# A change to a kernel

A Trainium2 kernel in raw Bass. Each change is traced through the code before it is run; then its result is given, and at the end why.

## The inputs

From the reference program:

~~~python
D_MODEL = 1024
BATCH = 1
SEQ = 128
DEPTH = 1
DEC_BATCH = 1
DEC_SEQ = 512
PAST_LEN = 256
GRID_W = 64
D_MIX = D_MODEL
D_RWKV = D_MIX // 2
D_CONV = D_MIX - D_RWKV
HEAD_DIM = 64
N_RWKV_HEADS = D_RWKV // HEAD_DIM
CONV_WIDTH = 31
LORA_W = 64
LORA_A = 64
LORA_G = 128
N_GROUPS = 4
N_EXP_PER_GROUP = 8
N_EXPERTS = N_GROUPS * N_EXP_PER_GROUP
TOP_K = 2
D_EXPERT = 256
N_MOD = 6
RMS_EPS = 1e-6
LN_EPS = 1e-5
GN_EPS = 64e-5
SHIFT_COLS = 3 * D_RWKV + LORA_W + LORA_A
IN_COLS = SHIFT_COLS + LORA_G + 2 * D_CONV
kernel_name = 'hymba_rwkv7_conformer_hmoe_diffusion_step'
~~~

The reference program's inputs, by name, type and shape:

~~~text
x_prompt: float32 [1, 128, 1024]
x_sample: float32 [1, 512, 1024]
state_rwkv: float32 [1, 1, 2, 8, 64, 64]
c: float32 [1, 1024]
c_ctx: float32 [1024]
ada_w: float32 [1, 1024, 6144]
ada_b: float32 [1, 6144]
norm1_g: float32 [1, 1024]
w_in: float32 [1, 1024, 2816]
tshift_mu: float32 [1, 2, 1664]
decay_w0: float32 [1, 2, 512]
decay_lora_b: float32 [1, 2, 64, 512]
iclr_a0: float32 [1, 2, 512]
iclr_lora_b: float32 [1, 2, 64, 512]
key_k: float32 [1, 2, 512]
key_a: float32 [1, 2, 512]
bonus_r_k: float32 [1, 2, 8, 64]
gate_lora_b: float32 [1, 128, 512]
gn_g: float32 [1, 512]
gn_b: float32 [1, 512]
conv_dw_w: float32 [1, 31, 512]
conv_dw_b: float32 [1, 512]
conv_ln_g: float32 [1, 512]
conv_ln_b: float32 [1, 512]
w_out: float32 [1, 1024, 1024]
norm2_g: float32 [1, 1024]
router_group_w: float32 [1, 1024, 4]
router_group_b: float32 [1, 4]
router_expert_w: float32 [1, 1024, 32]
router_expert_b: float32 [1, 32]
expert_w_gate: float32 [1, 32, 1024, 256]
expert_w_up: float32 [1, 32, 1024, 256]
expert_w_down: float32 [1, 32, 256, 1024]
final_norm_g: float32 [1024]
~~~

## The kernel

This version passes the check below. Parts that the changes do not touch are left out, as marked.

~~~python
from contextlib import ExitStack
import concourse.bass as bass
from concourse import mybir
F32 = mybir.dt.float32
I32 = mybir.dt.int32
U32 = mybir.dt.uint32
ALU = mybir.AluOpType
ACT = mybir.ActivationFunctionType
AX_X = mybir.AxisListType.X
P = 128
D = 1024
KD = D // P
# ... lines 13 to 40 left out
FIXED = NEXP - 3
NOV = 20
FIXED_EXPERTS = (0, 8, 16)
MISS = 1 << 20
SINGLES = [(2 + m, ((1 + m, P),)) for m in range(NHOT - 1)]
HOT = [(0, ((0, P),)), (1, ((0, P),)), (NHOT + 1, ((26, 32), (27, 32), (28, 32), (0, TAIL)))]
PAIRED = [(NHOT + 2 + m, ((a, 64), (b, 64))) for m, (a, b) in enumerate(((FIXED, 6), (7, 8), (9, 10)))]
QUADS = [(NHOT + 5 + m, tuple((k, 32) for k in ranks)) for m, ranks in enumerate(
    ((14, 18, 22), (11, 15, 19, 23), (12, 16, 20, 24), (13, 17, 21, 25)))]
NTILE = len(SINGLES) + len(HOT) + len(PAIRED) + len(QUADS) + 1
NSLOT = NTILE + NOV
ROWS = ([(NTILE - 1, ((FIXED + 1, 64), (FIXED + 2, 64))), PAIRED[0], SINGLES[0], QUADS[0]] + HOT
        + [SINGLES[1], QUADS[1], SINGLES[2], PAIRED[1], SINGLES[3], PAIRED[2], SINGLES[4], QUADS[2], QUADS[3]])
OVAT = 11
def ranks_of(n):
    return [k for k, _ in ROWS[n][1]]
CONSTS = [("ident", 128), ("headones", 128), ("ones", 128), ("gmask", 128), ("scanmask", 512),
# ... lines 58 to 69 left out
def slot_places(ranks):
    places, at = [], 0
    for k, w in ranks:
        stride = P // w
        places.append((k, w, at, stride, reversed_bits(at // w, stride.bit_length() - 1)))
        at += w
    return places
def room_of(k):
    return sum(w for _, ranks in ROWS for kk, w in ranks if kk == k)
def tail_shift():
    tile, ranks = HOT[2]
    _, w, _, stride, lane = slot_places(ranks)[3]
# ... lines 82 to 89 left out
    def announce(self, ins, sem, n):
        ins.then_inc(sem, 1)
        self.eng.wait_ge(sem, n)
def build(nc, ins, consts, pos, outs):
    ctx = ExitStack()
    with ctx:
# ... lines 96 to 99 left out
        ARENA = 53200
        arena = ctx.enter_context(nc.sbuf_tensor("arena", [P, ARENA], F32))
        psum = [ctx.enter_context(nc.psum_tensor(f"bank{i}", [P, 512], F32)) for i in range(8)]
        def view(off, *shape):
            n = 1
            for s in shape:
                n *= s
            v = arena[:, off:off + n]
            if len(shape) == 2:
                v = v.rearrange("p (a b) -> p a b", b=shape[1])
            if len(shape) == 3:
                v = v.rearrange("p (a b c) -> p a b c", b=shape[1], c=shape[2])
            return v
        class Region:
            def __init__(self, start, end=ARENA):
                self.at, self.end = start, end
            def take(self, *shape):
                n = 1
                for s in shape:
                    n *= s
                off = self.at
                self.at += n
                assert self.at <= self.end, (self.at, self.end)
                return view(off, *shape)
# ... lines 124 to 135 left out
        ident, headones, ones = const("ident"), const("headones"), const("ones")
        n1g = par[:, PAR["n1g"]:PAR["n1g"] + 8]
        regz = Region(keep.at)
        zbase = regz.at
# ... lines 140 to 147 left out
        XR, XK, SG, AV, CS, T0 = (regr.take(COLS) for _ in range(6))
# ... lines 149 to 163 left out
        PC = [regr.take(GC) for _ in range(2)]
# ... lines 165 to 177 left out
        NADA, NWIN = 3, 5
# ... lines 179 to 181 left out
        adaw = regf.take(NADA, KD * 512)
        adaw3 = view(zbase + 3 * PAIRS * ZT, KD * 512)
        adatmp = regf.take(2, 512)
        post = [rege.take(D // 2) for _ in range(TILES - 1)]
        post_same = rege.take(D // 2)
        gbuf = view(chain_at, T)
        sqr = view(chain_at, D)
        rows = view(chain_at + 2 * D, 4, P)
# ... lines 190 to 192 left out
        condP = view(set1_end, KD, 32)
        regh = Region(set1_at, set1_end)
        hT = regh.take(KD, T)
        wring = regh.take(NWIN, KD, P)
# ... lines 197 to 201 left out
        s_win = s_egu = [sem(f"w_in_or_gate_up_landed{b}") for b in range(NWIN)]
        EGU_FROM = [16 * len(range(b, 22, NWIN)) for b in range(NWIN)]
# ... lines 204 to 229 left out
        ZDONE = {tile: n + 1 for n, (_, tile) in enumerate(ZTILES)}
# ... lines 231 to 237 left out
        def ada_load(m):
# ... lines 239 to 241 left out
            b, w, _ = ada_buffer(m)
# ... lines 243 to 307 left out
        def act_front():
# ... lines 309 to 336 left out
            def turned(i):
                act.wait_ge(s_xT, i + 1)
                chain.announce(nc.scalar.activation(
                    hT[:, 0:4, i * P:(i + 1) * P], psum[4 + 2 * (i % 2)][:, :].rearrange("p (k t) -> p k t", t=P),
                    ACT.Copy), s_hTa, i + 1)
# ... lines 342 to 345 left out
            for i in range(TILES):
# ... lines 347 to 349 left out
                if i:
                    turned(i - 1)
            turned(TILES - 1)
            for part in range(2):
# ... lines 354 to 356 left out
                for k in (4 * part, 4 * part + 1):
                    for c, cols in enumerate((slice(0, P), slice(P, T))):
# ... lines 359 to 396 left out
        def dve_front():
# ... lines 398 to 418 left out
            def turned(i):
                dve.wait_ge(s_xT, i + 1)
                chain.announce(nc.vector.tensor_copy(
                    hT[:, 4:8, i * P:(i + 1) * P], psum[5 + 2 * (i % 2)][:, :].rearrange("p (k t) -> p k t", t=P)),
                    s_hTd, i + 1)
# ... lines 424 to 431 left out
            for i in range(TILES):
# ... lines 433 to 435 left out
                if i:
                    turned(i - 1)
            turned(TILES - 1)
# ... lines 439 to 445 left out
            for part in range(2):
                ks = slice(4 * part, 4 * part + 4)
# ... lines 448 to 458 left out
                for k in (4 * part + 2, 4 * part + 3):
                    for c, cols in enumerate((slice(0, P), slice(P, T))):
# ... lines 461 to 480 left out
        def ada_block(m):
# ... lines 482 to 486 left out
            w = w.rearrange("p (k n) -> p k n", k=KD)
            for k in range(KD):
# ... lines 489 to 523 left out
        def pe_front():
# ... lines 525 to 528 left out
            nc.tensor.transpose(psum[3][:, at:at + 16], crow[0:16, :], ident[0:16, 0:16]).then_inc(s_rowsT, 1)
            for i in range(TILES):
# ... lines 531 to 534 left out
                for k in range(KD):
                    mm = nc.tensor.transpose(psum[4 + 2 * (i % 2) + k // 4][:, (k % 4) * P:(k % 4 + 1) * P],
                                             xt[:, i, k * P:(k + 1) * P], ident)
                mm.then_inc(s_xT, 1)
                if i == 2:
                    pe.wait_ge(s_rows, ROWS_ALL)
                    pe.wait_ge(s_condT, 1)
                    nc.tensor.transpose(psum[3][:, 0:NPAR], parrow[0:NPAR, :], ident[0:NPAR, 0:NPAR])
                    nc.tensor.transpose(psum[3][:, NPAR:at], convrow[0:CW * 4, :], ident[0:CW * 4, 0:CW * 4]
# ... lines 544 to 549 left out
        wout = view(zbase, KD, D)
        gateb, gsig = view(zbase + 3 * PAIRS * ZT + ZT, DR), view(zbase + 3 * PAIRS * ZT + ZT + DR, T)
# ... lines 552 to 556 left out
        tok_in, pos_in = view(conv_at, D), view(conv_at + D, D)
# ... lines 558 to 570 left out
        def current(z, seg):
            d, _, off, n, _ = seg
            return z[:, off:off + n][:, ::-1] if d else z[:, off:off + n]
        def previous(z, seg):
            d, _, off, n, _ = seg
# ... lines 576 to 663 left out
        for _ev, _u, _ in order("pe"):
            for _use, _bank in USES.get(_ev, ()):
                FILLED[_u, _use] = len(FILLED) + 1
                READ[_u, _use] = 1 + sum(BANK[x] == _bank for _, x in READ)
# ... lines 668 to 693 left out
        def sp_mix():
            sp = nc.sync
            for ev, u, i in order("sp") + [("final", NU - 1, 0)]:
# ... lines 697 to 709 left out
                elif ev == "gram3":
# ... lines 711 to 713 left out
                    for b in range(4):
                        r = slice(16 * b, 16 * b + 16)
# ... lines 716 to 723 left out
                elif ev == "invstore":
# ... lines 725 to 734 left out
                    for b in range(4):
                        r = slice(16 * b, 16 * b + 16)
# ... lines 737 to 775 left out
        def act_mix(chain, events):
            act = nc.scalar
            for ev, u, i in events:
# ... lines 779 to 799 left out
                if ev in ("shift_r", "shift_k", "shift_v"):
                    m = ("shift_r", "shift_k", "shift_v").index(ev)
# ... lines 802 to 860 left out
                elif ev in ("pair_y", "pair_z"):
                    use = "p0" if ev == "pair_y" else "q0"
                    wait_filled(act, u, use)
                    for k in range(2):
                        r = slice(32 * k, 32 * k + 16)
# ... lines 866 to 911 left out
        def dve_mix(chain, events):
# ... lines 913 to 915 left out
            for ev, u, i in events:
# ... lines 917 to 958 left out
                elif ev in ("shift_r", "shift_k", "shift_v"):
                    m = ("shift_r", "shift_k", "shift_v").index(ev)
# ... lines 961 to 985 left out
                elif ev == "kn":
                    dve.wait_ge(s_exp, 3 * u + 3)
                    for s in segs:
                        c = slice(s[4], s[4] + s[3])
                        chain(nc.vector.scalar_tensor_tensor(KN[:, c], XK[:, c], pcol("kk", s[0], s[1]), T0[:, c],
                                                             ALU.mult, ALU.mult))
                elif ev == "kp0":
                    for h in range(2):
                        wait_read(dve, u, f"la{h}")
                    for s in segs:
                        c = slice(s[4], s[4] + s[3])
# ... lines 997 to 1023 left out
                elif ev == "rk":
                    for n, s in enumerate(segs):
                        c = slice(s[4], s[4] + s[3])
# ... lines 1027 to 1135 left out
        def pe_mix(events):
            pe = nc.tensor
            for ev, u, i in events:
# ... lines 1139 to 1146 left out
                if ev == "init":
                    pe.wait_ge(s_sl, 16 * 8)
                    for a in range(8):
                        mm = nc.tensor.transpose(psum[3][:, a * C:(a + 1) * C], SL[0:64, a], ident[0:64, 0:64])
                    mm.then_inc(s_slT, 1)
                elif ev in ("lora0", "lora1"):
# ... lines 1153 to 1161 left out
                    for s in part:
                        d, j, off, n, c0 = s
                        t0 = 0 if off == ZP else TP
                        for name, r in (("lw", slice(0, 64)), ("la", slice(64, 128))):
# ... lines 1166 to 1177 left out
                elif ev.startswith("gram"):
                    pe.wait_ge(s_ar, u + 1)
                    pe.wait_ge(s_bk, u + 1)
                    for q in (2 * int(ev[4:]),):
                        wait_free(pe, u, f"g{q}")
                        wait_free(pe, u, f"g{q + 1}")
                        for n in range(4):
                            gc_ = 2 * q + n
                            for h in range(2):
                                r = slice(64 * h, 64 * h + 64)
# ... lines 1188 to 1191 left out
                elif ev[:-1] in ("turn_bk", "turn_v"):
                    name = "t" if ev[:-1] == "turn_bk" else "v"
                    pe.wait_ge(s_bk if name == "t" else s_shiftD, (u + 1) * (1 if name == "t" else 3))
                    for q in (int(ev[-1]),):
                        wait_free(pe, u, f"{name}{q}")
                        for n in range(4):
                            g_ = 4 * q + n
                            src = BK[:, g_, :] if name == "t" else VP[:, g_ * C:g_ * C + P]
                            mm = nc.tensor.transpose(psum[BANK[f"{name}{q}"]][:, n * P:(n + 1) * P], src, ident)
# ... lines 1201 to 1213 left out
                elif ev in ("pair_y", "pair_z"):
# ... lines 1215 to 1219 left out
                    for n in range(32):
                        for k in range(2):
                            r = slice(32 * k, 32 * k + 16)
# ... lines 1223 to 1229 left out
                elif ev[:-1] in ("merge_y", "merge_z"):
                    wait_read(pe, u, "q0")
                    lo, hi = slice(0, 32), slice(32, 64)
                    for name in ({"merge_y": "y", "merge_z": "z"}[ev[:-1]],):
                        for h in (int(ev[-1]),):
# ... lines 1235 to 1239 left out
                            for n in range(16):
                                p_ = 16 * h + n
                                c = slice(32 * n, 32 * n + 32)
# ... lines 1243 to 1250 left out
                elif ev == "X":
# ... lines 1252 to 1261 left out
                    for k, gc_ in enumerate(chunks(u, i)):
                        for h in range(2):
                            r = slice(64 * h, 64 * h + 64)
# ... lines 1265 to 1276 left out
                elif ev == "S":
# ... lines 1278 to 1282 left out
                    for k, gc_ in enumerate(chunks(u, i)):
                        for h in range(2):
                            hc = slice(C * h, C * h + C)
# ... lines 1286 to 1288 left out
                elif ev == "Y":
# ... lines 1290 to 1293 left out
                    for part in range(2):
                        for k, gc_ in enumerate(chunks(u, i)):
                            for h in range(2):
                                r = slice(64 * h, 64 * h + 64)
# ... lines 1298 to 1306 left out
                elif ev == "final":
                    pe.wait_ge(s_ST, step_at(u, 1) + 2)
                    for a in range(8):
                        mm = nc.tensor.transpose(psum[6 + a // 4][0:64, (a % 4) * P:(a % 4 + 1) * P],
                                                 ST[:, 0, a, :], ident)
                    mm.then_inc(s_slT, 1)
        EXPERT = 3 * 2048
        NB = 5
        ebuf = [ARENA - (n + 1) * EXPERT for n in range(NB)]
        low = ebuf[4]
        regp = Region(wbase, low)
        LOADS = []
        for _n in range(NTILE):
            if _n == OVAT:
                LOADS.append("overflow")
            LOADS += [k for k in ranks_of(_n) if k not in LOADS]
        LAST_USE = {k: n for n in range(NTILE) for k in ranks_of(n)}
        OVTURN = LOADS.index("overflow")
        tab = regp.take(NSLOT, 4)
# ... lines 1326 to 1331 left out
        regs = Region(low, ebuf[2])
# ... lines 1333 to 1337 left out
        xtmp, xsq = view(xtmp_at, D), regs.take(D)
# ... lines 1339 to 1343 left out
        rwg, lgc = regs.take(2, KD * 36), regs.take(2, 36)
        rstd_p = regs.take(PAIRS, TP)
        lg, sel, cand, top8, low4 = regs.take(36), regs.take(32), regs.take(32), regs.take(8), regs.take(4)
        xT = view(zbase + 3 * PAIRS * ZT + ZT, KD, P)
        regx = Region(zbase + 3 * PAIRS * ZT + 8 * C, zbase + 3 * PAIRS * ZT + ZT)
        mcol, lgrow, gcol = regx.take(40), regx.take(72), regx.take(2, KD)
        mrow = view(zbase + 3 * PAIRS * ZT + ZT + DR + T, P)
        regl = Region(keep.at - 2 * DR, keep.at)
        rw_, rb = regl.take(KD, 36), regl.take(36)
# ... lines 1353 to 1355 left out
        slots, ovrows = dram("slots", [NSLOT * P, 4], I32), dram("overflow_weight_rows", [P * NOV, 1], I32)
# ... lines 1357 to 1373 left out
        def conv_tokens(i):
            at = 0 if i == 0 else P + 15 + (i - 1) * P
            return slice(at, at + P)
# ... lines 1377 to 1408 left out
        def landings(t):
            return sum(LOADS[n] != "overflow" for n in range(t % NB, t + 1, NB))
        def buffer_free(t, part):
            sp = nc.sync
            if t < NB:
                return
            if LOADS[t - NB] == "overflow":
                sp.wait_ge(s_gu, OVAT + 1)
            elif part < 2:
                sp.wait_ge(s_gu, LAST_USE[LOADS[t - NB]] + 1)
            else:
                sp.wait_ge(s_edown, LAST_USE[LOADS[t - NB]] + 1)
        def experts_load(turns):
            sp = nc.sync
            number = {}
            for parts in ((0, 1), (2,)):
                for t in turns:
                    k, b = LOADS[t], ebuf[t % NB]
# ... lines 1427 to 1429 left out
                    elif t not in number:
                        number[t] = sp.value_load(eid[0:1, k:k + 1].bitcast(I32), min_val=0, max_val=NEXP - 1)
                    for m in parts:
                        name = ("expert_w_gate", "expert_w_up", "expert_w_down")[m]
                        sp.dma_start(view(b + 2048 * m, 2048), ins[name][0, bass.ds(number[t], 1)].rearrange(
                            "o (p c) f -> p (o c f)", p=P)).then_inc((s_egu, s_edw)[m == 2][t % NB], 16)
        def load_groups():
            groups = []
            for t in range(NB, len(LOADS)):
# ... lines 1439 to 1442 left out
                behind = (LAST_USE.get(LOADS[n - NB]) for n in (last, t)) if last else (0, 1)
                first, second = behind
                if last and (first == second or LAST_USE[LOADS[last]] == LAST_USE[LOADS[t]] == NTILE - 1):
# ... lines 1446 to 1449 left out
        def pe_out():
# ... lines 1451 to 1471 left out
            def router_rows(step):
                if step == 0:
                    pe.wait_ge(s_s0, 2)
                    pe.wait_ge(s_rw, 16 * 7)
                    nc.tensor.transpose(psum[6][:, MCOL:MCOL + 40], mrow[0:40, :], ident[0:40, 0:40]).then_inc(s_rwsum, 1)
                elif step == 1:
                    pe.wait_ge(s_rwtaken, 1)
                    for c in range(2):
                        for k in range(KD):
                            mm = nc.tensor.matmul(psum[6][0:1, LROW + 36 * c:LROW + 36 * c + 36],
                                                  mcol[:, 16 * c + k:16 * c + k + 1],
                                                  rw_[:, k], start=(k == 0), stop=(k == KD - 1))
# ... lines 1484 to 1528 left out
            def turn(q):
                i = WTILES[q]
                for h, taken in ((0, s_xTa), (1, s_xTd)):
                    pe.wait_ge(s_x2, 2 * q + h + 1)
                    if q:
                        pe.wait_ge(taken, q)
                    else:
                        pe.wait_ge(s_mixa, 5)
                    for k in range(4):
                        mm = nc.tensor.transpose(psum[4 + h][:, k * P:(k + 1) * P],
                                                 x2[i][:, (4 * h + k) * P:(4 * h + k + 1) * P], ident)
                    mm.then_inc(s_xt2, 1)
            def logits(q):
# ... lines 1542 to 1547 left out
                for k in range(KD):
                    if k % 4 == 0:
                        pe.wait_ge((s_xTa, s_xTd)[k // 4], q + 1)
                    mm = nc.tensor.matmul(psum[6 + q % 2][:, 36 * i:36 * i + 36], xT[:, k], w[:, k],
                                          start=(k == 0), stop=(k == KD - 1))
                mm.then_inc(s_lg, 1)
            for q, i in enumerate(WTILES):
                if i == 0:
                    pe.wait_ge(s_mixa, 5)
                for n in range(2):
# ... lines 1558 to 1577 left out
                    if q == TILES - 1 and n == 0:
                        turn(q - 1)
                if 0 < q < TILES - 1:
                    turn(q - 1)
                    logits(q - 1)
            turn(TILES - 1)
            logits(TILES - 1)
        def dve_out(chain):
# ... lines 1586 to 1641 left out
            chain.announce(nc.vector.scalar_tensor_tensor(
                gcol, mcol[:, 0:32].rearrange("p (c m k) -> p c m k", m=2, k=KD)[:, :, 1], 1.0,
                mcol[:, 32:40].unsqueeze(1).broadcast_to([P, 2, KD]), ALU.add, ALU.mult), s_rwtaken, 1)
# ... lines 1645 to 1673 left out
            def residual(q, n):
# ... lines 1675 to 1677 left out
                o = slice(n * 512, n * 512 + 512)
# ... lines 1679 to 1716 left out
            def list_values():
                tok = const("lanes")[:, 0:TILES]
                for k in range(2):
                    at = slice(k * TILES, (k + 1) * TILES)
                    chain(nc.vector.tensor_scalar(vals[:, at, 0], tok, float(-MISS), None, ALU.add))
                    chain(nc.vector.tensor_scalar(vals[:, at, 1], tok, float(k * T - MISS), None, ALU.add))
# ... lines 1723 to 1725 left out
            for c in range(2):
                chain(nc.vector.tensor_tensor(rwg[:, c].rearrange("p (k e) -> p k e", e=36), rw_,
                                              gcol[:, c].unsqueeze(2).broadcast_to([P, KD, 36]), ALU.mult))
# ... lines 1729 to 1813 left out
        NLANE = 2 * TILES
        routing = Region(zbase + 6 * D + 512, wbase)
        key, gt, onehot, prod, diag = (routing.take(32), routing.take(32), routing.take(32), routing.take(3, 32),
                                       routing.take(3, 32))
        kc, rank, vec = routing.take(1), routing.take(1), routing.take(3)
        vrow = routing.take(3, 32)
        nti, ntf, ob, back = routing.take(32), routing.take(33), routing.take(32), routing.take(32)
        isov, slot = routing.take(TILES, 32), routing.take(TILES, 32)
        pick = routing.take(2, TILES, 32)
        where, lane_tile = routing.take(2, 2 * TILES), routing.take(2, 2 * TILES)
        t1, t2 = routing.take(TILES), routing.take(TILES)
        vals = routing.take(NLANE, 3)
        lane_hot = routing.take(NLANE, P)
# ... lines 1827 to 1833 stand in the diff
        NG = 4
        regm = Region(zbase, wbase)
        xe, xeT = regm.take(NG, D), regm.take(2, KD, P)
        hid, hidT = regm.take(2, 256), regm.take(2, 2, P)
        eo = regm.take(3, D)
        rtab = regm.take(5)
        last_at, last_hot = regm.take(1), regm.take(TILES, P)
        gain_step, gain_first, fgain = regm.take(D), sh2b[:, 1], sh2b[:, 0]
        tail, is_hot = regm.take(TILES, 32), regm.take(32)
        NSTAT = NTILE - 1
        OVP = (OVAT - 1) % 2
        LAST_BUFFERS = [LOADS.index(k) % NB for k in ranks_of(NSTAT)]
        spare = [b for b in range(NB) if b not in LAST_BUFFERS][0]
        assert spare in [LOADS.index(k) % NB for k in ranks_of(NSTAT - 1)]
        rege = Region(ebuf[spare], ebuf[spare] + EXPERT)
        ya, fsq = rege.take(TILES, D), rege.take(D)
        yb = [xe[:, i] for i in range(NG)] + [eo[:, 2]]
        EOL = NSTAT % 2
        s_edw = [sem(f"expert_down_landed{b}") for b in range(NB)]
# ... lines 1853 to 1859 left out
        s_tab, s_slotst = sem("slots_ready"), sem("slots_stored")
        s_first, s_rows0 = sem("first_tile_marks"), sem("first_tile_rows")
        s_lane = sem("lane_numbers_landed")
        s_gat = [sem(f"expert_rows_gathered{b}") for b in range(NG)]
        s_escat = [sem(f"expert_out_scattered{b}") for b in range(2)]
        s_fst = sem("final_stored")
        s_et, s_eTa, s_eTd = (sem(n) for n in (
            "expert_rows_turned", "xeT_low_ready", "xeT_high_ready"))
        s_gu, s_silu2, s_hid, s_ht, s_hT, s_edown, s_eod = (sem(n) for n in (
# ... lines 1869 to 1874 left out
        s_fg, s_xf, s_fout = sem("final_gains_landed"), sem("final_sum_ready"), sem("final_ready")
        from concourse.bass import IndirectOffsetOnAxis as At
        def dve_route(chain):
            dve = nc.vector
            e_ = slice(0, 32)
# ... lines 1880 to 1891 left out
            chain.announce(nc.vector.tensor_tensor(diag[e_], ident[e_, e_].unsqueeze(1).broadcast_to(v3),
                                                   vec[e_].unsqueeze(2).broadcast_to(v3), ALU.mult), s_pos, 2)
            dve.wait_ge(s_vec, 1)
            chain.announce(nc.vector.tensor_copy(eid[0:1].bitcast(I32), psum[0][0:1, 0:32]), s_ids, 1)
# ... lines 1896 to 1898 left out
            for j in range(2):
                chain(nc.vector.tensor_scalar(at0[:, :, j], in0[:, :, j], 2.0, float(j + 1), ALU.mult, ALU.add))
            chain(nc.vector.scalar_tensor_tensor(lane0, in0, float(CAP), at0, ALU.is_lt, ALU.mult))
# ... lines 1902 to 1906 left out
            for k in range(2):
                at, sl = slice(k * TILES, (k + 1) * TILES), [P, TILES, P]
                chain.announce(nc.vector.tensor_tensor(lane_hot[:, at], lane_at.unsqueeze(1).broadcast_to(sl),
                                                       mark0[:, at].unsqueeze(2).broadcast_to(sl), ALU.is_equal),
                               s_first, k + 1)
            chain(nc.vector.memset(ntf[:, 0:1], 0.0))
            chain(nc.vector.memset(tab, 0.0))
            dve.wait_ge(s_vec, 2)
            chain(nc.vector.tensor_copy(vrow, psum[2][:, 0:96].rearrange("p (v e) -> p v e", e=32)))
            base, room, over = (vrow[:, v] for v in range(3))
            chain(nc.vector.scalar_tensor_tensor(nti.bitcast(I32), counts, 127.0, room, ALU.add, ALU.subtract))
            chain(nc.vector.tensor_scalar(nti.bitcast(I32), nti.bitcast(I32), 7, None, ALU.arith_shift_right))
# ... lines 1919 to 1924 stand in the diff
            shift, more = tail_shift()
            chain(nc.vector.tensor_scalar(is_hot, room, float(P), None, ALU.is_gt))
            chain(nc.vector.tensor_tensor(past, in_expert, room.unsqueeze(1).broadcast_to(B5), ALU.subtract))
            chain(nc.vector.scalar_tensor_tensor(tail, past, float(-TAIL), is_hot.unsqueeze(1).broadcast_to(B5),
# ... lines 1929 to 1937 stand in the diff
            chain(nc.vector.tensor_tensor(slot, slot, isov, ALU.add))
            chain(nc.vector.tensor_tensor(slot, slot, past, ALU.add))
            chain(nc.vector.scalar_tensor_tensor(slot, tail, float(shift), slot, ALU.mult, ALU.add))
            chain(nc.vector.tensor_tensor(pick, oh, slot.unsqueeze(1).broadcast_to(four), ALU.mult))
            w0, w1 = where[:, 0].bitcast(I32), where[:, 1].bitcast(I32)
            chain(nc.vector.tensor_reduce(lane_tile[:, 0].rearrange("p (k i) -> p k i", i=TILES), pick, AX_X, ALU.add))
            chain(nc.vector.tensor_copy(w1, lane_tile[:, 0]))
            chain(nc.vector.tensor_scalar(w0, w1, 127, None, ALU.bitwise_and))
            chain(nc.vector.tensor_scalar(w1, w1, -128, None, ALU.bitwise_and))
            chain(nc.vector.tensor_copy(lane_tile, where.bitcast(I32)))
            dve.wait_ge(s_ge, 3)
            chain(nc.vector.tensor_reduce(t1, gexp, AX_X, ALU.add))
            chain(nc.vector.scalar_tensor_tensor(t2, t3, 1.0, t1, ALU.add, ALU.mult))
            chain(nc.vector.reciprocal(vals[:, 0:TILES, 2], t2))
            chain(nc.vector.tensor_tensor(vals[:, TILES:NLANE, 2], vals[:, 0:TILES, 2], t3, ALU.mult))
            for k in range(2):
                at = slice(k * TILES, (k + 1) * TILES)
                sl, st, sv = [P, TILES, P], [P, TILES, NSLOT], [P, TILES, 3, NSLOT]
                chain(nc.vector.tensor_tensor(lane_hot[:, at], lane_at.unsqueeze(1).broadcast_to(sl),
                                              lane_tile[:, 0, at].unsqueeze(2).broadcast_to(sl), ALU.is_equal))
                chain(nc.vector.tensor_tensor(tile_hot[:, at], const("slot_row").unsqueeze(1).broadcast_to(st),
# ... lines 1959 to 1964 stand in the diff
            chain(nc.vector.scalar_tensor_tensor(ova[e_], inc[e_], m_, ova[e_], ALU.is_gt, ALU.mult))
            chain(nc.vector.scalar_tensor_tensor(ovc[e_], const("lane_row")[e_, 0:32], float(-NEXP), ova[e_], ALU.add, ALU.mult))
            chain(nc.vector.tensor_reduce(oint[e_, 0:1], ovc[e_], AX_X, ALU.add))
# ... lines 1968 to 1973 stand in the diff
                                          float(MISS), None, ALU.add))
            chain(nc.vector.tensor_scalar(tab[:, :, 3], psum[3][:, 0:NSLOT], float(TP - MISS), None, ALU.is_ge))
            chain.announce(nc.vector.tensor_copy(tab[:, :, 2], psum[3][:, 2 * NSLOT:3 * NSLOT]), s_tab, 1)
            dve.wait_ge(s_tabsum, 2)
            chain.announce(nc.vector.scalar_tensor_tensor(ovid[:, 0:NOV].bitcast(I32), psum[7][:, 0:NOV], float(P),
                                                          const("lanes")[:, 0:1].broadcast_to([P, NOV]), ALU.mult, ALU.add),
                           s_ids, 2)
        def act_route(chain):
            act = nc.scalar
            act.wait_ge(s_wo, 2 * TILES)
            for n in range(NG):
                ins_ = nc.scalar.activation(xe[:, n], ones[:, 0:1].broadcast_to([P, D]), ACT.Copy, scale=0.0)
                if n < NG - 1:
                    chain(ins_)
            chain.announce(ins_, s_ge, 1)
# ... lines 1989 to 1994 stand in the diff
            nc.tensor.matmul(psum[4][:, 0:32], ones, total, start=True, stop=True)
            nc.tensor.matmul(psum[4][0:32, 32:34], total, ones[:, 0:2], start=True, stop=True).then_inc(s_cnt, 1)
            in_expert = psum[5][:, 0:32 * TILES]
            nc.tensor.matmul(in_expert, const("before"), both.rearrange("p i e -> p (i e)"), start=True, stop=False)
            nc.tensor.matmul(in_expert, ones, before_.rearrange("p i e -> p (i e)"),
                             start=False, stop=True).then_inc(s_cnt, 1)
            pe.wait_ge(s_pos, 1)
            nc.tensor.matmul(psum[0][0:2, 0:32], const("lanes")[0:32, 0:2], onehot[0:32],
                             start=True, stop=True).then_inc(s_vec, 1)
            pe.wait_ge(s_pos, 2)
            nc.tensor.matmul(psum[2][:, 0:96], ones[0:32, :], diag[0:32].rearrange("p v e -> p (v e)"),
                             start=True, stop=True).then_inc(s_vec, 1)
# ... lines 2007 to 2015 stand in the diff
                mm = nc.tensor.matmul(psum[3][:, 0:3 * NSLOT], lane_hot[:, n], tile_val[:, n].rearrange("p v s -> p (v s)"),
                                      start=(n == 0), stop=(n == NLANE - 1))
            mm.then_inc(s_tabsum, 1)
            pe.wait_ge(s_pos, 5)
            nc.tensor.matmul(psum[7][:, 0:NOV], ones[0:32, :], ovc[0:32, 0:NOV],
                             start=True, stop=True).then_inc(s_tabsum, 1)
        def gather(pool, n):
            if n >= NG:
                pool.wait_ge(s_et, n - NG + 1)
            pool.indirect_dma_start(out=xe[:, n % NG], out_offset=None, in_=h2d,
                                    in_offset=At(ap=(tab[:, ROWS[n][0], 0:1] if n else rows0).bitcast(U32), axis=0),
                                    bounds_check=T - 1, oob_is_err=False).then_inc(s_gat[n % NG], 16)
        def scatter(pool, n):
            pool.wait_ge(s_eod, n + 1)
            pool.indirect_dma_start(out=yexp, out_offset=At(ap=tab[:, ROWS[n][0], 1:2].bitcast(U32), axis=0),
                                    in_=eo[:, n % 2], in_offset=None,
                                    bounds_check=2 * T - 1, oob_is_err=False).then_inc(s_escat[n % 2], 16)
# ... lines 2033 to 2039 stand in the diff
            for n in range(1, NG - 1):
                gather(pool, n)
            pool.indirect_dma_start(out=yexp, out_offset=At(ap=tab[:, ROWS[NSTAT][0], 1:2].bitcast(U32), axis=0),
                                    in_=xe[:, NG - 1], in_offset=None,
                                    bounds_check=2 * T - 1, oob_is_err=False).then_inc(s_clear, 16)
            pool.wait_ge(s_clear, 16)
            for n in range(NSTAT):
                if n + NG - 1 < NTILE:
                    gather(pool, n + NG - 1)
                if n == OVAT - 2:
                    pool_overflow()
                scatter(pool, n)
        def overflow_rounds(engine):
            engine.wait_ge(s_ids, 2)
            return engine.value_load(ovid[0:1, 23:24].bitcast(I32), min_val=1, max_val=NOV)
        def slot_column(n):
            return slots.rearrange("(p a) b -> p a b", p=P)[:, bass.ds(n, 1), :]
        def weight_row(n):
            return ovrows.rearrange("(p a) b -> p a b", p=P)[:, bass.ds(n, 1), :]
        def pool_overflow():
# ... lines 2060 to 2062 left out
            buffer = ebuf[OVTURN % NB]
            pool.wait_ge(s_slotst, 32)
            with pool.Fori(0, rounds) as i:
                pool.wait_ge(s_clear, i * 16 + 16)
                pool.dma_start(rtab[:, 0:4].unsqueeze(1).bitcast(I32), slot_column(i + NTILE)).then_inc(s_rtab, 16)
                pool.dma_start(rtab[:, 4:5].unsqueeze(1).bitcast(I32), weight_row(i), allow_slow_non_contiguous=True).then_inc(s_rtab, 16)
# ... lines 2069 to 2073 left out
                pool.wait_ge(s_edown, LAST_USE[LOADS[OVTURN - NB]] + 1)
                for m, name in enumerate(("expert_w_gate", "expert_w_up", "expert_w_down")):
                    pool.indirect_dma_start(out=view(buffer + 2048 * m, 2048), out_offset=None,
# ... lines 2077 to 2089 left out
        def pe_overflow():
            pe = nc.tensor
            rounds = overflow_rounds(pe)
            gu, wd = wview(ebuf[OVTURN % NB])
            pe.wait_ge(s_eTa, OVAT + 1)
            pe.wait_ge(s_eTd, OVAT + 1)
            pe.wait_ge(s_eod, OVAT)
            with pe.Fori(0, rounds) as i:
                pe.wait_ge(s_ovin, i * 64 + 64)
                for c in range(KD):
                    mm = nc.tensor.transpose(psum[c // 4][:, (c % 4) * P:(c % 4 + 1) * P], eo[:, 2, c::KD], ident)
# ... lines 2101 to 2103 left out
                for c in range(KD):
                    mm = nc.tensor.matmul(psum[2 + OVP][:, :], xeT[:, OVP, c], gu[:, :, c, :], start=(c == 0), stop=(c == KD - 1))
                mm.then_inc(s_ovpe, 1)
                pe.wait_ge(s_ovdve, i * 4 + 2)
                for c in range(2):
                    mm = nc.tensor.transpose(psum[4][:, c * P:(c + 1) * P], hid[:, OVP, c::2], ident)
# ... lines 2110 to 2116 left out
        def act_overflow():
            act = nc.scalar
            rounds = overflow_rounds(act)
            act.wait_ge(s_gu, OVAT)
            with act.Fori(0, rounds) as i:
                act.wait_ge(s_ovpe, i * 4 + 1)
                nc.scalar.activation(xeT[:, OVP, 0:4], psum[0][:, :].rearrange("p (k t) -> p k t", t=P),
                                     ACT.Copy).then_inc(s_ovact, 1)
                act.wait_ge(s_ovpe, i * 4 + 2)
                nc.scalar.activation(hid[:, OVP], psum[2 + OVP][:, 0:256], ACT.Silu).then_inc(s_ovact, 1)
        def dve_overflow():
            dve = nc.vector
            rounds = overflow_rounds(dve)
            dve.wait_ge(s_gu, OVAT)
            with dve.Fori(0, rounds) as i:
                dve.wait_ge(s_ovpe, i * 4 + 1)
                nc.vector.tensor_copy(xeT[:, OVP, 4:8], psum[1][:, :].rearrange("p (k t) -> p k t", t=P)).then_inc(s_ovdve, 1)
                dve.wait_ge(s_rtab, i * 32 + 32)
                nc.vector.scalar_tensor_tensor(eo[:, 2], gain_step, rtab[:, 3:4], gain_first, ALU.mult, ALU.add
                                               ).then_inc(s_gain, 1)
                dve.wait_ge(s_ovact, i * 2 + 2)
                nc.vector.tensor_tensor(hid[:, OVP], hid[:, OVP], psum[2 + OVP][:, 256:512], ALU.mult).then_inc(s_ovdve, 1)
                dve.wait_ge(s_ovpe, i * 4 + 3)
                nc.vector.tensor_copy(hidT[:, OVP], psum[4][:, 0:256].rearrange("p (k t) -> p k t", t=P)).then_inc(s_ovdve, 1)
                dve.wait_ge(s_gain, i + 1)
                dve.wait_ge(s_ovpe, i * 4 + 4)
                nc.vector.scalar_tensor_tensor(eo[:, 2, 0:512], psum[5][:, :], rtab[:, 2:3], eo[:, 2, 0:512],
                                               ALU.mult, ALU.mult)
# ... lines 2145 to 2180 stand in the diff
                    pe.wait_ge(s_hT, n)
                for c in range(2):
                    mm = nc.tensor.transpose(psum[4][:, c * P:(c + 1) * P], hid[:, n % 2, c::2], ident)
                mm.then_inc(s_ht, 1)
                pe.wait_ge(s_hT, n + 1)
                if n:
                    pe.wait_ge(s_eod, n)
                for t in map(LOADS.index, ranks_of(n)):
                    pe.wait_ge(s_edw[t % NB], 16 * landings(t))
                for h in range(2):
                    for c in range(2):
                        for r, b in column_tiles(n):
                            _, wd = wview(b)
# ... lines 2194 to 2207 stand in the diff
                act.wait_ge(s_et, n + 1)
                if n >= 2:
                    act.wait_ge(s_gu, n - 1)
# ... lines 2211 to 2223 stand in the diff
                if n + 1 < NTILE:
                    turned(n + 1)
        def dve_experts(chain):
            dve = nc.vector
            def turned(n):
                dve.wait_ge(s_et, n + 1)
                if n >= 2:
                    dve.wait_ge(s_gu, n - 1)
                chain.announce(nc.vector.tensor_copy(xeT[:, n % 2, 4:8], psum[1][:, :].rearrange("p (k t) -> p k t", t=P)),
                             s_eTd, n + 1)
            def gains(n):
# ... lines 2235 to 2239 left out
                chain(nc.vector.scalar_tensor_tensor(eo[:, n % 2], gain_step, tab[:, ROWS[n][0], 3:4], gain_first,
                                                     ALU.mult, ALU.add))
            def out(n):
                dve.wait_ge(s_edown, n + 1)
                w = tab[:, ROWS[n][0], 2:3]
                chain(nc.vector.scalar_tensor_tensor(eo[:, n % 2, 0:512], psum[5][:, :], w, eo[:, n % 2, 0:512],
                                                     ALU.mult, ALU.mult))
                chain.announce(nc.vector.scalar_tensor_tensor(eo[:, n % 2, 512:1024], psum[6][:, :], w, eo[:, n % 2, 512:1024],
                                                            ALU.mult, ALU.mult), s_eod, n + 1)
            def last_marks():
                chain(nc.vector.tensor_copy(last_at, tab[:, ROWS[NSTAT][0], 0:1].bitcast(I32)))
                for i in range(TILES):
# ... lines 2252 to 2264 stand in the diff
                if n + 1 < NTILE:
                    turned(n + 1)
                gains(n)
                out(n)
                if n == 2:
                    last_marks()
        def tok_dst(i):
            return outs["y_prompt"][0] if i == 0 else outs["y_sample"][0, (i - 1) * P:i * P, :]
        def sp_end():
            sp = nc.sync
            rounds = overflow_rounds(sp)
            sp.wait_ge(s_edown, NSTAT)
            sp.wait_ge(s_et, NTILE)
# ... lines 2278 to 2290 left out
        def pe_end():
            pe = nc.tensor
            def second(i):
# ... lines 2294 to 2296 left out
                for h in range(2):
                    nc.tensor.matmul(sum_bank(i, h)[:, :], ident, yb[i][:, 512 * h:512 * h + 512], start=True, stop=False)
# ... lines 2299 to 2305 left out
            pe.wait_ge(s_hT, NTILE)
            pe.wait_ge(s_hid, NTILE)
            second(0)
            pe.wait_ge(s_eod, NTILE)
# ... lines 2310 to 2345 left out
        def _(sp):
# ... lines 2347 to 2357 left out
            for t in range(len(FIXED_EXPERTS), NB):
# ... lines 2359 to 2363 left out
        def _(act):
# ... lines 2365 to 2370 left out
        def _(dve):
# ... lines 2372 to 2379 left out
        def _(pool):
# ... lines 2381 to 2386 left out
        def _(pe):
# ... lines 2388 to 2393 left out
def _constants():
# ... lines 2395 to 2397 left out
    c["ident"] = np.eye(P)
# ... lines 2399 to 2411 left out
    for tile, ranks in reversed(ROWS):
        for k, w, _, stride, lane in slot_places(ranks):
# ... lines 2414 to 2417 left out
            first[2, k] = P * NTILE - first[0, k]
    first[2, 0] -= tail_shift()[0]
    own = np.zeros(P)
    for at, e in enumerate(FIXED_EXPERTS):
# ... lines 2422 to 2427 left out
    return np.concatenate([c[n] for n, _ in CONSTS], 1).astype(np.float32)
# ... lines 2429 to 2446 left out
def kernel(**inputs):
# ... lines 2448 to 2461 left out
    return tuple(results[f"out_{name}"] for name, _ in _OUTS)
~~~

## The check

Each version is built for the chip and then run in the instruction-level simulator with its race detector on. The run must end, and the outputs must be finite and agree with the reference within bounds. A version can fail by a data race, a semaphore race, a deadlock, NaN or inf, wrong values, a read of memory that it has not written, or a refusal by the build. The simulator fills memory that was never written with NaN and refuses most reads of bytes that still belong to an earlier tile. The race detector takes semaphore waits and drains, with what follows from them, as order. Queue order serves between TensorE's matmuls and transposes, except in the row-tile case below; on another engine it does not order a compute instruction's write after an earlier compute instruction's read, whatever the distance. It also counts as data races, when nothing orders them, two engines on one PSUM bank and 32-partition quadrant, reads included; two matmuls from different row tiles of one tiling mode into one bank and quadrant; and two Pool instructions in which different Q7 cores both read or both write the same 16 partitions, the cores being counted from each operand's start partition. A wait on an engine's compute instruction covers its earlier compute instructions. Most reads of SBUF or PSUM bytes last written under another tensor's name are refused, padding included.

## Change 1, to the kernel above

~~~diff
--- before.py
+++ after.py
@@ -1827,7 +1827,7 @@
         tile_hot = routing.take(NLANE, NSLOT)
         tile_val = routing.take(NLANE, 3, NSLOT)
         inc, ova, ovc, oint = routing.take(32), routing.take(32), routing.take(32), routing.take(2)
-        rows0 = routing.take(1)
+        rows0, row_form = routing.take(1), routing.take(P)
         lane_at = routing.take(P)
         past, less, stride_less = pick[:, 0], pick[:, 1], ova
         PAIR0 = slice(FIXED_EXPERTS[1], FIXED_EXPERTS[2] + 1, FIXED_EXPERTS[2] - FIXED_EXPERTS[1])
@@ -1919,6 +1919,8 @@
             chain(nc.vector.tensor_scalar(ntf[:, 1:33], nti.bitcast(I32), 0.0, None, ALU.max))
             chain(nc.vector.tensor_tensor_scan(ob, const("ones")[:, 0:32], ntf[:, 0:32], 0.0, ALU.mult, ALU.add))
             chain(nc.vector.scalar_tensor_tensor(back, ob, float(P), over, ALU.mult, ALU.add))
+            dve.wait_ge(s_rows0, 1)
+            chain.announce(nc.vector.tensor_copy(row_form[0:2], psum[1][0:2, 0:P]), s_rows0, 2)
             chain(nc.vector.tensor_scalar(stride_less, room, 32.0, 2.0, ALU.is_le, ALU.mult))
             chain(nc.vector.scalar_tensor_tensor(stride_less, room, 64.0, stride_less, ALU.is_le, ALU.add))
             B5, four = [P, TILES, 32], [P, 2, TILES, 32]
@@ -1929,9 +1931,9 @@
                                                  ALU.is_ge, ALU.mult))
             chain(nc.vector.scalar_tensor_tensor(less, tail, float(more), stride_less.unsqueeze(1).broadcast_to(B5),
                                                  ALU.mult, ALU.add))
-            dve.wait_ge(s_rows0, 1)
-            chain.announce(nc.vector.tensor_scalar(rows0.bitcast(I32), psum[1][:, 0:1], float(MISS), None, ALU.add),
-                           s_rows0, 2)
+            dve.wait_ge(s_rows0, 3)
+            chain.announce(nc.vector.tensor_scalar(rows0.bitcast(I32), psum[6][:, 0:1], float(MISS), None, ALU.add),
+                           s_rows0, 4)
             chain(nc.vector.tensor_tensor(slot, past, base.unsqueeze(1).broadcast_to(B5), ALU.add))
             chain(nc.vector.scalar_tensor_tensor(isov, past, 0.0, back.unsqueeze(1).broadcast_to(B5), ALU.is_ge, ALU.mult))
             chain(nc.vector.scalar_tensor_tensor(past, past, 0.0, less, ALU.min, ALU.mult))
@@ -1959,6 +1961,8 @@
                                               lane_tile[:, 1, at].unsqueeze(2).broadcast_to(st), ALU.is_equal))
                 chain.announce(nc.vector.tensor_tensor(tile_val[:, at], tile_hot[:, at].unsqueeze(2).broadcast_to(sv),
                                                        vals[:, at].unsqueeze(3).broadcast_to(sv), ALU.mult), s_pos, 2 + k + 1)
+            dve.wait_ge(s_et, 1)
+            chain.announce(nc.vector.tensor_copy(xeT[:, 0, 4:8], psum[1][:, :].rearrange("p (k t) -> p k t", t=P)), s_eTd, 1)
             m_ = const("lanes")[e_, 0:1]
             chain(nc.vector.tensor_tensor(inc[e_], ob[e_], ntf[e_, 1:33], ALU.add))
             chain(nc.vector.tensor_scalar(ova[e_], ob[e_], m_, None, ALU.is_le))
@@ -1968,6 +1972,8 @@
             chain(nc.vector.tensor_scalar(oint[e_, 1:2], oint[e_, 0:1], float(NEXP), None, ALU.add))
             chain.announce(nc.vector.tensor_scalar(ovc[e_, 0:NOV], ident[e_, 0:NOV], oint[e_, 1:2], None, ALU.mult), s_pos, 5)
             chain(nc.vector.tensor_scalar(ovid[0:1, 23:24].bitcast(I32), inc[0:1, 31:32], 1.0, None, ALU.max))
+            dve.wait_ge(s_silu2, 1)
+            chain.announce(nc.vector.tensor_tensor(hid[:, 0], hid[:, 0], psum[2][:, 256:512], ALU.mult), s_hid, 1)
             dve.wait_ge(s_tabsum, 1)
             ti = tab.bitcast(I32)
             chain(nc.vector.tensor_scalar(ti[:, :, 0:2], psum[3][:, 0:2 * NSLOT].rearrange("p (v s) -> p s v", v=2),
@@ -1989,6 +1995,36 @@
             act.wait_ge(s_mx, TILES)
             chain.announce(nc.scalar.activation(gexp, gexp, ACT.Exp), s_ge, 2)
             chain.announce(nc.scalar.activation(t3, t3, ACT.Exp), s_ge, 3)
+        def wview(b):
+            gu = view(b, 4096).rearrange("p (m c f) -> p m c f", m=2, c=KD)
+            return gu, view(b + 4096, 2, D)
+        def column_tiles(n):
+            return [(slice(at, at + w), ebuf[LOADS.index(k) % NB]) for k, w, at, _, _ in slot_places(ROWS[n][1])]
+        def turn(n):
+            pe = nc.tensor
+            pe.wait_ge(s_gat[n % NG], 16 * (n // NG + 1))
+            if n:
+                pe.wait_ge(s_eTa, n)
+                pe.wait_ge(s_eTd, n)
+            for c in range(KD):
+                mm = nc.tensor.transpose(psum[c // 4][:, (c % 4) * P:(c % 4 + 1) * P], xe[:, n % NG, c::KD], ident)
+            mm.then_inc(s_et, 1)
+        def gate_up(n):
+            pe = nc.tensor
+            pe.wait_ge(s_eTa, n + 1)
+            pe.wait_ge(s_eTd, n + 1)
+            for t in map(LOADS.index, ranks_of(n)):
+                pe.wait_ge(s_egu[t % NB], EGU_FROM[t % NB] + 32 * landings(t))
+            if n == 1:
+                pe.wait_ge(s_tab, 1)
+            if n >= 2:
+                pe.wait_ge(s_hid, n - 1)
+            for c in range(KD):
+                for r, b in column_tiles(n):
+                    gu, _ = wview(b)
+                    mm = nc.tensor.matmul(psum[2 + n % 2][r, :], xeT[:, n % 2, c, r], gu[:, :, c, :],
+                                          start=(c == 0), stop=(c == KD - 1))
+            mm.then_inc(s_gu, 1)
         def pe_route():
             pe = nc.tensor
             pe.wait_ge(s_oh, TILES)
@@ -2007,9 +2043,13 @@
             for n in range(NLANE):
                 if n % TILES == 0:
                     pe.wait_ge(s_first, n // TILES + 1)
-                mm = nc.tensor.matmul(psum[1][:, 0:2], lane_hot[:, n], vals[:, n, 0:2],
+                mm = nc.tensor.matmul(psum[1][0:2, 0:P], vals[:, n, 0:2], lane_hot[:, n],
                                       start=(n == 0), stop=(n == NLANE - 1))
             mm.then_inc(s_rows0, 1)
+            pe.wait_ge(s_rows0, 2)
+            nc.tensor.transpose(psum[6][:, 0:2], row_form[0:2], ident[0:2, 0:2]).then_inc(s_rows0, 1)
+            turn(0)
+            gate_up(0)
             for n in range(NLANE):
                 if n % TILES == 0:
                     pe.wait_ge(s_pos, 2 + n // TILES + 1)
@@ -2033,7 +2073,7 @@
         def pool_experts(chain):
             pool = nc.gpsimd
             pool.wait_ge(s_ge, 1)
-            pool.wait_ge(s_rows0, 2)
+            pool.wait_ge(s_rows0, 4)
             pool.wait_ge(s_h2st, 16 * TILES)
             gather(pool, 0)
             pool.wait_ge(s_tab, 1)
@@ -2145,36 +2185,8 @@
                 nc.vector.scalar_tensor_tensor(eo[:, 2, 512:1024], psum[6][:, :], rtab[:, 2:3], eo[:, 2, 512:1024],
                                                ALU.mult, ALU.mult).then_inc(s_ovdve, 1)
                 dve.wait_ge(s_ovdve, i * 4 + 4)
-        def wview(b):
-            gu = view(b, 4096).rearrange("p (m c f) -> p m c f", m=2, c=KD)
-            return gu, view(b + 4096, 2, D)
-        def column_tiles(n):
-            return [(slice(at, at + w), ebuf[LOADS.index(k) % NB]) for k, w, at, _, _ in slot_places(ROWS[n][1])]
         def pe_experts():
             pe = nc.tensor
-            def turn(n):
-                pe.wait_ge(s_gat[n % NG], 16 * (n // NG + 1))
-                if n:
-                    pe.wait_ge(s_eTa, n)
-                    pe.wait_ge(s_eTd, n)
-                for c in range(KD):
-                    mm = nc.tensor.transpose(psum[c // 4][:, (c % 4) * P:(c % 4 + 1) * P], xe[:, n % NG, c::KD], ident)
-                mm.then_inc(s_et, 1)
-            def gate_up(n):
-                pe.wait_ge(s_eTa, n + 1)
-                pe.wait_ge(s_eTd, n + 1)
-                for t in map(LOADS.index, ranks_of(n)):
-                    pe.wait_ge(s_egu[t % NB], EGU_FROM[t % NB] + 32 * landings(t))
-                if n == 1:
-                    pe.wait_ge(s_tab, 1)
-                if n >= 2:
-                    pe.wait_ge(s_hid, n - 1)
-                for c in range(KD):
-                    for r, b in column_tiles(n):
-                        gu, _ = wview(b)
-                        mm = nc.tensor.matmul(psum[2 + n % 2][r, :], xeT[:, n % 2, c, r], gu[:, :, c, :],
-                                              start=(c == 0), stop=(c == KD - 1))
-                mm.then_inc(s_gu, 1)
             def down(n):
                 pe.wait_ge(s_hid, n + 1)
                 if n:
@@ -2194,14 +2206,16 @@
                             mm = nc.tensor.matmul(psum[5 + h][r, :], hidT[:, n % 2, c, r], wd[:, c, h * 512:(h + 1) * 512],
                                                   start=(c == 0), stop=(c == 1))
                 mm.then_inc(s_edown, 1)
-            turn(0)
             for n in range(NTILE):
                 if n == OVAT:
                     pe_overflow()
-                gate_up(n)
-                if n + 1 < NTILE:
-                    turn(n + 1)
+                if n:
+                    gate_up(n)
+                    if n + 1 < NTILE:
+                        turn(n + 1)
                 down(n)
+                if n == 0:
+                    turn(1)
         def act_experts(chain):
             act = nc.scalar
             def turned(n):
@@ -2211,13 +2225,14 @@
                 chain.announce(nc.scalar.activation(xeT[:, n % 2, 0:4], psum[0][:, :].rearrange("p (k t) -> p k t", t=P),
                                                   ACT.Copy), s_eTa, n + 1)
             turned(0)
-            act.wait_ge(s_tab, 1)
-            act.dma_start(slots.rearrange("(p a) b -> p a b", p=P), tab.bitcast(I32)).then_inc(s_slotst, 16)
             for n in range(NTILE):
                 if n == OVAT:
                     act_overflow()
                 act.wait_ge(s_gu, n + 1)
                 chain.announce(nc.scalar.activation(hid[:, n % 2], psum[2 + n % 2][:, 0:256], ACT.Silu), s_silu2, n + 1)
+                if n == 0:
+                    act.wait_ge(s_tab, 1)
+                    act.dma_start(slots.rearrange("(p a) b -> p a b", p=P), tab.bitcast(I32)).then_inc(s_slotst, 16)
                 if n == 0:
                     act.wait_ge(s_ids, 2)
                     act.dma_start(ovrows.rearrange("(p a) b -> p a b", p=P), ovid[:, 0:NOV].unsqueeze(2).bitcast(I32)).then_inc(s_slotst, 16)
@@ -2252,13 +2267,13 @@
                     chain(nc.vector.tensor_scalar(last_hot[:, i], const("lane_row"), float(P * i), last_at,
                                                   ALU.add, ALU.is_equal))
             dve.wait_ge(s_tab, 1)
-            turned(0)
             for n in range(NTILE):
                 if n == OVAT:
                     dve_overflow()
-                dve.wait_ge(s_silu2, n + 1)
-                chain.announce(nc.vector.tensor_tensor(hid[:, n % 2], hid[:, n % 2], psum[2 + n % 2][:, 256:512],
-                                                     ALU.mult), s_hid, n + 1)
+                if n:
+                    dve.wait_ge(s_silu2, n + 1)
+                    chain.announce(nc.vector.tensor_tensor(hid[:, n % 2], hid[:, n % 2], psum[2 + n % 2][:, 256:512],
+                                                         ALU.mult), s_hid, n + 1)
                 dve.wait_ge(s_ht, n + 1)
                 chain.announce(nc.vector.tensor_copy(hidT[:, n % 2], psum[4][:, 0:256].rearrange("p (k t) -> p k t", t=P)),
                              s_hT, n + 1)
~~~

### Trace

1. The diff, hunk by hunk.
 - Scratch: `row_form = routing.take(P)` is placed between `rows0` and `lane_at`, so `lane_at` moves up 128 floats.
 - `dve_route`: copies `psum[1][0:2, 0:P]` to `row_form` (`s_rows0` 2). `rows0` now comes from `psum[6][:, 0:1]` (wait 3, announce 4).
 - `dve_route`: adds the `xeT[:, 0, 4:8]` copy (waits `s_et` 1, announces `s_eTd` 1) and the `hid[:, 0]` product (waits `s_silu2` 1, announces `s_hid` 1).
 - `wview`, `column_tiles`, `turn` and `gate_up` move ahead of `pe_route`.
 - `pe_route`: operands are swapped into `psum[1][0:2, 0:P]`, then come a transpose to `psum[6]`, `turn(0)` and `gate_up(0)`.
 - `pool_experts`: waits for `s_rows0` 4.
 - `pe_experts`: n = 0 keeps only `down(0)`, then `turn(1)`.
 - `act_experts`: the `slots` store goes after the first Silu.
 - `dve_experts`: `turned(0)` and the product for n = 0 go away.

2. Are the swapped operands right? Before, the output was [lane, v] = sum over tokens of `lane_hot` times `vals`. With `vals[:, n, 0:2]` stationary (K=128, M=2) and `lane_hot[:, n]` moving (N=128), the output is [v, lane] on partitions 0 and 1. `row_form[0:2]` is [2,128] and `ident[0:2, 0:2]` is [2,2], so the transpose gives [128,2], and column 0 is v = 0. The values are integers near -2^20 plus zeros, so the extra trip does not alter them. All 128 columns of `psum[1][0:2]` are written before the copy. The values are right.

3. `s_rows0`: PE 1, DVE 2 (after wait 1), PE 3 (after wait 2), DVE 4 (after wait 3). No two increments are open together. Pool waits for 4, which covers the write of `rows0`. No semaphore race.

4. Banks.
 - `psum[6]` last held logits for q = 4; `pe.wait_ge(s_oh, TILES)` opens `pe_route`. The exact reader is left out, but that wait is the one under which the routing starts.
 - `turn(0)` writes `psum[0]` and `psum[1]`. DVE read `psum[0]` for `eid` (`s_ids` 1) and `psum[1]` for `row_form`, both at or before `s_rows0` 2, for which PE waited.
 - `gate_up(0)` writes `psum[2]`. Its `vrow` read on DVE precedes the `row_form` copy, so the same wait covers it.
 - The table sum uses `psum[3]`; `gate_up(1)` writes it only after `s_tab` 1.
 - `down(0)` writes `psum[6]` after `s_hT` 1, later on DVE than the `rows0` read.
 - ACT reads `psum[2][:, 0:256]` and announces `s_silu2` 1 before DVE reads columns 256 to 511.
 No bank conflict.

5. Is there a cycle? PE in `turn(0)` waits on `s_gat[0]` 16. Pool's gather 0 needs `s_ge` 1, `s_rows0` 4 and `s_h2st`; DVE reaches 4 using only PE's step 3. `gate_up(0)` needs `s_eTa` 1 (ACT, after `s_et` 1) and `s_eTd` 1. DVE reaches its `s_et` wait after `s_ge` 3 and after `s_pos` 3 and 4, none of which needs PE to pass `gate_up`. PE then does the table sum. DVE announces `s_pos` 5 and waits for `s_silu2` 1. ACT gives that after `s_gu` 1, and its wait for `s_tab` now stands behind the Silu. Left in front of it, the wait would have closed a loop, so moving it is needed. `turn(1)` needs `s_eTa` 1 and `s_eTd` 1, both done. A middle trip n = 5 has `gate_up(5)`, `turn(6)`, `down(5)` as before; at n = 15 the `n + 1 < NTILE` guard stops `turn`. No deadlock.

6. Weights for row 0: ranks FIXED+1 and FIXED+2 are loads 0 and 1, in `ebuf[0]` and `ebuf[1]`. The printed load loop starts at `len(FIXED_EXPERTS)` = 3, so loads 0 to 2 belong to the fixed part, whose lines are left out. The `s_egu` thresholds are unchanged. Closed as far as printed.

7. Do `xeT` and `hid` overlap live scratch when written during routing? In `regm`, relative to `zbase`: `xe` 0–4096, `xeT` 4096–6144, `hid` 6144–6656. `routing` starts at 6*1024 + 512 = 6656. They do not overlap. `hidT` (6656–7168) does, but it is written only after the route on DVE. Closed by `Region(zbase + 6 * D + 512, wbase)`.

8. Where does the grown `routing` end? NHOT = 6, since five `SINGLES` are used. NTILE = 5+3+3+4+1 = 16, NSLOT = 36, NLANE = 10. Running sums:
 - three 32s and two 96s: 288
 - kc, rank, vec: 293
 - vrow: 389
 - nti, ntf, ob, back: 518
 - isov, slot: 838
 - pick: 1158
 - where, lane_tile: 1198
 - t1, t2: 1208
 - vals: 1238
 - lane_hot: 2518
 - tile_hot: 2878
 - tile_val: 3958
 - inc, ova, ovc, oint: 4056
 - rows0: 4057
 Before, `lane_at` was 4057–4185, that is `zbase` + 10713–10841. Now `row_form` has 10713–10841 and `lane_at` 10841–10969.

9. What does `regm` hold there? `hidT` to 7168, `eo` to 10240, `rtab` to 10245, `last_at` to 10246, `last_hot` (640) to 10886, `gain_step` 10886–11910, `tail` to 12070, `is_hot` to 12102. The old routing end, 10841, was 45 floats below `gain_step`. The new `lane_at` covers the first 83 floats of `gain_step`, 10886–10969. The region's assert sees only `wbase`, beyond 12102, so the build does not notice.

10. Is `gain_step` live while `lane_at` is? `lane_at` is read by the first `lane_hot` build and again in the late `for k in range(2)` loop before `s_pos` 3 and 4. The writer of `gain_step` is left out, as are five lines of `gains`. The printed layout bears on it: `tail` and `is_hot`, written during routing, are taken from `regm` behind `gain_step`, not from `routing`. `past`, `less` and `stride_less` are squeezed into `pick` and `ova`. Both choices fit a `gain_step` that must not be touched during routing, for instance a gain row spread by DMA in the meantime. In that case the DMA write and DVE's reads of `lane_at` have no wait between them, since the old layout needed none. If instead DVE writes `gain_step` inside `gains(0)`, the overlap is harmless.

11. `last_hot` (10246–10886) also covers 45 floats of `lane_at`, but it is written at n = 2 on DVE, long after `lane_at` is finished. Harmless.

12. Weighing. The orders of semaphores, banks and queues all close. The one open place is the shift of `lane_at` onto `gain_step`, an overlap certain by the sums, whose harm depends on an unprinted writer. The layout speaks for an early writer, which would show as an unordered DMA write against Vector reads of `lane_at`. The forecast is a data race, with moderate confidence.

Verdict before the run: it fails with a data race (chance of passing: 40 in 100).

### Result

The version failed with a data race.

~~~text
RaceCondition: Single-core race (core 0)
WRITE(arena) without proper synchronization with prior op WRITE(arena) that updates final_gains_landed to 32, but this WRITE only waited on final_gains_landed >= 0. Both are SDMA packets (numbered per (queue, engine) ring, over the whole run, in the order their producers registered them): prior is packets on HWDGE queue of SP (qSPDynamicHW) engines 0,1,2,3,4,5,6,7,8,9,10,11,12,13,14,15 (#182 on engine 0); current is packets on HWDGE queue of SP (qSPDynamicHW) engines 0,1,2,3,4,5,6,7,8,9,10,11,12,13,14,15 (#183 on engine 0): same ring (engine 0), but no packet from #182 up to (not including) #1 [cut]
Prior Instruction I-348 :  SP DMACopy wait:S[w_out_summed]>=10 out=[dt.float32@arena_set+13460:[[53200, 128], [1, 1024]]] in=[dt.float32@modrows_set+11264:[[0, 128], [1, 1024]]] queue=qSPDynamicHW mode=Copy oob_is_err=True cce_op=AluOpType.bypass single_packet=False ant_dge_precooked=True  update:S[final_gains_landed]+=16
Current Instruction I-349 :  SP DMACopy out=[dt.float32@arena_set+13415:[[53200, 128], [1, 128]]] in=[dt.float32@table_constants_set+1543:[[1671, 128], [1, 128]]] queue=qSPDynamicHW mode=Copy oob_is_err=True cce_op=AluOpType.bypass single_packet=False ant_dge_precooked=True  update:S[lane_numbers_landed]+=16
~~~

## Trying a fix

Steps 8 to 10 found it: prior I-348 fills `gain_step` at 13460, current I-349 fills shifted `lane_at` at 13415, 83 floats shared; the message is cut. `row_form` needs space outside that sequence: `lane_hot[:, 0]` is free between `s_rows0` 1 and 3, under existing waits.

~~~diff
--- before.py
+++ after.py
@@ -1828,5 +1828,5 @@
         tile_val = routing.take(NLANE, 3, NSLOT)
         inc, ova, ovc, oint = routing.take(32), routing.take(32), routing.take(32), routing.take(2)
-        rows0, row_form = routing.take(1), routing.take(P)
+        rows0, row_form = routing.take(1), lane_hot[:, 0]
         lane_at = routing.take(P)
         past, less, stride_less = pick[:, 0], pick[:, 1], ova
~~~

`lane_at` returns to end at 13415, below `gain_step`. The matmuls reading `lane_hot` finish before `s_rows0` 1, so the Vector copy may reuse it; the transpose finishes before `s_rows0` 3, for which Vector waits before rebuilding `lane_hot`. No new space or count arises. A fault in the early `turn(0)` and `gate_up(0)`, hidden until now or resting on left-out lines, remains the risk, and it looks small. Chance of passing: 85 in 100.

The patched version passed the check.

The run confirms that the overlap was the fault and that no second one hid behind it in the check; a chip was not tried. The patch cures it: `lane_at` is back where it was, and every part of change 1 stays, `row_form` only moving into `lane_hot[:, 0]`. No wait was added and no overlap given up. The early `turn(0)` and `gate_up(0)` passed only together with the rest.

## Why change 1 failed

The deciding rule, on the Trainium skill's DMA page, is that the same queue or engine does not order two DMAs; a completion wait does. Before the change the two DMAs needed no wait, because their buffers stood 45 floats apart. A wait between these two DMAs alone would only choose which buffer is spoiled; while the buffers overlap, the later DMA must also wait for the last read of what the earlier one filled.

A chip would be harmed: whichever write lands last on a shared byte, the lane numbers or `gain_step` are wrong there.

The trace in hindsight. The forecast was right. Steps 8 and 9 decided it; their sums recount.

Step 10 guessed at the left-out writer of `gain_step`; the message settles it as an early SP DMA. Steps 10 and 12 foresaw a race with "DVE's reads of `lane_at`"; the reported pair is two DMA writes, one filling each buffer.

Step 5 says DVE reaches 4 "using only PE's step 3"; it also needs `s_vec` 1 and 2 and `s_rows0` 1, all incremented earlier by PE, so no cycle follows.

Steps 4 and 6 rested partly on left-out lines; the pass of the patched version shows that neither doubt fails the check.

To carry over. When a buffer is taken in the middle of a region that is laid over another region, recompute the absolute range of every later buffer and compare it with every buffer of the other layout that is in use at the same time, whichever engine or DMA fills it; the region's end assert does not see such an overlap.
